# A change to a kernel

A Trainium2 kernel in Tile for eight cores. Each change is traced through the code before it is run; then its result is given, and at the end why.

## The inputs

From the reference program:

~~~python
D_MODEL = 1024
BATCH = 1
SEQ = 1024
DEPTH = 1
GLA_HEADS = 4
GLA_DK = 64
GLA_DV = 128
GLA_GATE_RANK = 16
GLA_GATE_TEMP = 16.0
GLA_CHUNK = 64
SWA_HEADS = 8
SWA_KV_HEADS = 2
SWA_HEAD_DIM = 64
SWA_WINDOW = 128
SWA_BLOCK = 128
PEER_HEADS = 8
PEER_N_KEYS = 128
PEER_N_EXPERTS = PEER_N_KEYS * PEER_N_KEYS
PEER_QUERY_DIM = 256
PEER_TOPK = 16
PEER_TOKEN_BLOCK = 128
RMS_EPS = 1e-6
GLA_QK_WIDTH = GLA_HEADS * GLA_DK
GLA_WIDTH = GLA_HEADS * GLA_DV
SWA_WIDTH = SWA_HEADS * SWA_HEAD_DIM
SWA_KV_WIDTH = SWA_KV_HEADS * SWA_HEAD_DIM
MIX_WIDTH = GLA_WIDTH + SWA_WIDTH
IN_WIDTH = 2 * GLA_QK_WIDTH + GLA_WIDTH + GLA_GATE_RANK + GLA_WIDTH + SWA_WIDTH + 2 * SWA_KV_WIDTH
kernel_name = "hymba_gla_swa_peer_adaln"
_drawn_inputs = setup_float32
def setup_float32(seed: int = 0) -> dict:
    key = jax.random.key(0)
    ks = jax.random.split(key, 24)
    f32 = jnp.float32
    n = lambda k, shape, sc: (jax.random.normal(k, shape, f32) * sc)
    gain = lambda k, shape: 1.0 + 0.02 * jax.random.normal(k, shape, f32)
    half = PEER_QUERY_DIM // 2
    return {
        "x": n(ks[0], (BATCH, SEQ, D_MODEL), 1.0),
        "c": n(ks[1], (BATCH, D_MODEL), 1.0),
        "w_ada": n(ks[2], (DEPTH, D_MODEL, 6 * D_MODEL), 0.5 * D_MODEL ** -0.5),
        "b_ada": n(ks[3], (DEPTH, 6 * D_MODEL), 0.02),
        "norm1_g": gain(ks[4], (DEPTH, D_MODEL)),
        "norm2_g": gain(ks[5], (DEPTH, D_MODEL)),
        "w_in": n(ks[6], (DEPTH, D_MODEL, IN_WIDTH), D_MODEL ** -0.5),
        "w_gla_alpha": n(ks[7], (DEPTH, GLA_GATE_RANK, GLA_QK_WIDTH), GLA_GATE_RANK ** -0.5),
        "b_gla_alpha": n(ks[8], (DEPTH, GLA_QK_WIDTH), 0.1),
        "gla_norm_g": gain(ks[9], (DEPTH, GLA_WIDTH)),
        "swa_sinks": n(ks[10], (DEPTH, SWA_HEADS), 0.5),
        "swa_norm_g": gain(ks[11], (DEPTH, SWA_WIDTH)),
        "w_out": n(ks[12], (DEPTH, MIX_WIDTH, D_MODEL), MIX_WIDTH ** -0.5),
        "w_peer_q": n(ks[13], (DEPTH, D_MODEL, PEER_HEADS * PEER_QUERY_DIM), D_MODEL ** -0.5),
        "peer_keys_1": n(ks[14], (DEPTH, PEER_N_KEYS, half), half ** -0.5),
        "peer_keys_2": n(ks[15], (DEPTH, PEER_N_KEYS, half), half ** -0.5),
        "peer_u": n(ks[16], (DEPTH, PEER_N_EXPERTS, D_MODEL), D_MODEL ** -0.5),
        "peer_v": n(ks[17], (DEPTH, PEER_N_EXPERTS, D_MODEL), 0.2),
        "final_g": gain(ks[18], (D_MODEL,)),
    }
def setup_float32(seed=0):
    import zlib
    import numpy as np
    out = dict(_drawn_inputs(seed))
    spreads = {}
    factors = {'norm1_g': 7.195,
     'norm2_g': 64.0,
     'b_gla_alpha': 8.0,
     'gla_norm_g': 22.964,
     'swa_sinks': 200.0,
     'swa_norm_g': 64.0,
     'final_g': 26.028}
    for name, (base, spread) in spreads.items():
        noise = np.random.default_rng([zlib.crc32(name.encode()), seed]).standard_normal(out[name].shape)
        drawn = base * np.exp(spread * noise) if base else spread * noise
        out[name] = __import__('jax').numpy.asarray(drawn.astype(out[name].dtype))
    for name, factor in factors.items():
        out[name] = (out[name] * factor).astype(out[name].dtype)
    return out
def setup_inputs():
    return {k: jnp.asarray(v).astype(jnp.bfloat16) for k, v in setup_float32(0).items()}
~~~

## The kernel

This version passes the check below. Parts that the changes do not touch are left out, as marked.

~~~python
import numpy as np
import concourse.bass as bass
from concourse import mybir
BF = mybir.dt.bfloat16
F32 = mybir.dt.float32
I32 = mybir.dt.int32
AF = mybir.ActivationFunctionType
OP = mybir.AluOpType
AX = mybir.AxisListType
CORES = ("core_a", "core_b", "hbm")
GROUPS = [list(range(8))]
P = 128
NEG = -3.0e38
def input_shard_spec():
    return {
        "w_ada": (None, None, CORES),
        "b_ada": (None, CORES),
        "peer_u": (None, CORES, None),
        "peer_v": (None, CORES, None),
    }
def _cand_pairs():
    return [(i, j) for i in range(16) for j in range(16) if (i + 1) * (j + 1) <= 16]
def kernel(tc, ins, outs):
    nc = tc.nc
    out = outs[0]
    A = {k: v for k, v in ins.items()}
# ... lines 27 to 40 left out
    NCAND = len(pairs)
# ... lines 42 to 45 left out
    with es:
        const = es.enter_context(tc.sbuf_pool(name="const", bufs=1))
        ps = es.enter_context(tc.psum_pool(name="ps", bufs=1))
        utp = es.enter_context(tc.sbuf_pool(name="utp", bufs=1))
        slots = es.enter_context(tc.sbuf_pool(name="slots", bufs=1, side="right"))
        def mm_tile(name="mm"):
            return ps.tile([P, 512], F32, name=name, tag="mm", bufs=3)
        def tp_tile(name="tp"):
            return ps.tile([P, 1024], BF, name=name, tag="tp", bufs=2)
        def tu_tile(dt=BF, name="tu"):
            return ps.tile([P, 1024 if dt == BF else 512], dt, name=name, tag="tu", bufs=1)
        def acc_tile(name="acc"):
            return ps.tile([P, 512], F32, name=name, tag="acc", bufs=2)
        def xchg(dst, src, repeat=None, rearrange=None):
            with tc.collective(replica_groups=GROUPS, shared_outs=[dst], sems=1) as cc:
                (recv,) = cc.sems
                inc = cc.remote_dma_broadcast_einops(dst, src, remote_sem=recv, repeat=repeat, rearrange=rearrange)
                cc.wait_inc(recv, inc, acquire=[dst])
                return cc.last_trigger
        def after(later, earlier, sync=True):
            tc.add_manual_dep(later.ins, earlier.ins.name, mybir.DependencyInfo(
                mybir.DependencyClass.Sync if sync else mybir.DependencyClass.NoSync, mybir.DependencyReason.DATA))
        nc.scalar.preload_act_table_set("natural_log_exp_and_others")
        pid = nc.sync.partition_id()
        identf = const.tile([P, P], F32, name="identf")
        nc.scalar.dma_start(out=identf[:], in_=ident_tab[:, :])
        identb = const.tile([P, P], BF, name="identb")
        nc.vector.tensor_copy(identb[:], identf[:])
        onesb = const.tile([P, P], BF, name="onesb")
        nc.vector.memset(onesb[:], 1.0)
        eps = const.tile([P, 1], F32, name="eps")
        nc.vector.memset(eps[:], 1e-6)
        cols = const.tile([P, 40], F32, name="cols")
        modc = const.tile([P, 48], F32, name="modc")
        gs1 = const.tile([P, 8], F32, name="gs1")
        gs2 = const.tile([P, 8], F32, name="gs2")
        x1T = const.tile([P, 8, P], F32, name="x1T")
        h2T = const.tile([P, 8, P], BF, name="h2T")
        UT = utp.tile([P, 16, 8, P], BF, name="UT", tag="ut")
        def rs_exp(dst, src, tmp, scale):
            nc.scalar.activation(tmp, src, AF.Ln, bias=eps[:, 0:1], scale=scale)
            nc.scalar.activation(dst, tmp, AF.Exp, scale=-0.5)
        fr = tc.sbuf_pool(name="front", bufs=1)
        front = fr.__enter__()
        crow = front.tile([8, P], BF, name="crow")
        nc.sync.dma_start(out=crow[:, :], in_=A["c"][0].rearrange("(r p) -> r p", p=P))
        wada = slots.tile([P, 8, 768], BF, name="wada", tag="ws")
        wsrc = A["w_ada"][0].rearrange("(k p) n -> p k n", p=P)
        nc.scalar.dma_start(out=wada[:, :, 0:384], in_=wsrc[:, :, 0:384])
        xn = front.tile([P, 2, 1024], BF, name="xn", tag="f4b")
# ... lines 96 to 99 left out
        rows = front.tile([14, P], BF, name="rows")
        rows2 = front.tile([18, P], BF, name="rows2")
        nc.scalar.dma_start(out=rows[0:6, :], in_=A["b_ada"][0].rearrange("(r p) -> r p", p=P))
        nc.scalar.dma_start(out=rows[6:14, :], in_=A["norm1_g"][0].rearrange("(r p) -> r p", p=P))
        for r0, nr, name in ((16, 2, "b_gla_alpha"), (0, 8, "norm2_g"), (8, 4, "gla_norm_g"), (12, 4, "swa_norm_g")):
            nc.gpsimd.dma_start(out=rows2[r0:r0 + nr, :], in_=A[name][0].rearrange("(r p) -> r p", p=P))
        win = slots.tile([P, 8, 2320], BF, name="win", tag="big")
        isrc = A["w_in"][0].rearrange("(k p) n -> p k n", p=P)
        nc.sync.dma_start(out=win[:, :, 256:512], in_=isrc[:, :, 256:512])
        dneg = front.tile([P, 256], F32, name="dneg")
        nc.sync.dma_start(out=dneg[:], in_=swa_tab[bass.ds(pid * 128, 128), :])
        pmask = front.tile([P, 8], F32, name="pmask")
        nc.sync.dma_start(out=pmask[:], in_=pm_tab[bass.ds(pid, 1), :].squeeze(0).partition_broadcast(P))
        walpha = front.tile([16, 256], BF, name="walpha")
        nc.gpsimd.dma_start(out=walpha[:], in_=A["w_gla_alpha"][0])
        causal = front.tile([P, P], F32, name="causal")
        nc.gpsimd.dma_start(out=causal[:], in_=causal_tab[:, :])
        sinkb = front.tile([P, 8], BF, name="sinkb")
        nc.gpsimd.dma_start(out=sinkb[:], in_=A["swa_sinks"][0].partition_broadcast(P))
        bias_s = front.tile([P, 8, 256], F32, name="bias_s")
# ... lines 120 to 123 left out
        sc1 = front.tile([P, 8], F32, name="sc1")
# ... lines 125 to 129 left out
        ck = front.tile([P, 8, 2], BF, name="ck")
# ... lines 131 to 141 left out
        modm = front.tile([P, 6], F32, name="modm")
# ... lines 143 to 145 left out
        modall = front.tile([P, 8, 6], F32, name="modall")
        sent = xchg(modall[:], modm[:], repeat="R p f -> S p R f")
        for a, b in ((512, 1040), (1552, 2320), (0, 256), (1040, 1552)):
            after(nc.sync.dma_start(out=win[:, :, a:b], in_=isrc[:, :, a:b]), sent)
        wout = slots.tile([P, 8, 1024], BF, name="wout", tag="ws")
        after(nc.sync.dma_start(out=wout[:], in_=A["w_out"][0].rearrange("(k p) n -> p k n", p=P)), sent)
        kn = front.tile([P, 2, P], BF, name="kn")
        after(nc.sync.dma_start(out=kn[:, 0, :], in_=A["peer_keys_1"][0]), sent)
        after(nc.sync.dma_start(out=kn[:, 1, :], in_=A["peer_keys_2"][0]), sent)
        keysT = const.tile([P, 2, P], BF, name="keysT")
        usrc = A["peer_u"][0].rearrange("(e p) (k d) -> p e k d", p=P, k=8)
        for e in range(0, 16, 4):
            after(nc.sync.dma_start(out=UT[:, e:e + 4, :, :], in_=usrc[:, e:e + 4, :, :]), sent)
        def turn_u(e):
            ups = tu_tile(name="ups")
            for k in range(8):
                nc.tensor.transpose(ups[:, 128 * k:128 * k + 128], UT[:, e, k, :], identb[:])
            for hh in range(2):
                cp = nc.scalar.copy if hh else nc.vector.tensor_copy
                cp(UT[:, e, 4 * hh:4 * hh + 4, :].rearrange("p k t -> p (k t)"), ups[:, 512 * hh:512 * hh + 512])
        sqj = front.tile([P, 2, 1024], BF, name="sqj", tag="f4a")
        rsx = front.tile([P, 2], F32, name="rsx")
        rsd = front.tile([P, 2], F32, name="rsd")
        dg = front.tile([P, 2, 2, P], BF, name="dg")
# ... lines 170 to 176 left out
        for k2 in range(4):
            xp = mm_tile("xp") if k2 < 3 else acc_tile("xp")
            for k in (2 * k2, 2 * k2 + 1):
                for t in range(2):
                    for hl in range(2):
                        nc.tensor.matmul(xp[:, 256 * (k % 2) + 128 * t:256 * (k % 2) + 128 * t + 128],
                                         xn[:, t, 128 * k:128 * k + 128], dg[:, t, hl, :], start=(hl == 0), stop=(hl == 1))
                xr.append(xp[:, 256 * (k % 2):256 * (k % 2) + 256])
        nc.vector.tensor_copy(modc[:], modall[:].rearrange("p r f -> p (r f)"))
        shift1, scale1, gate1 = modc[:, 0:8], modc[:, 8:16], modc[:, 16:24]
        shift2, scale2, gate2 = modc[:, 24:32], modc[:, 32:40], modc[:, 40:48]
        nc.vector.scalar_tensor_tensor(gs1[:], scale1, 1.0, cols[:, 8:16], OP.add, OP.mult)
        hT = front.tile([P, 8, 2, 256], BF, name="hT")
        hf = front.tile([P, 8, 256], F32, name="hf")
        for k in range(8):
            nc.scalar.activation(hT[:, k, 0, :], xr[k], AF.Identity, bias=shift1[:, k:k + 1], scale=gs1[:, k:k + 1])
            nc.vector.tensor_scalar(hf[:, k, :], xr[k], gs1[:, k:k + 1], shift1[:, k:k + 1], OP.mult, OP.add)
            (nc.gpsimd if k % 2 else nc.vector).tensor_tensor(hT[:, k, 1, :], hf[:, k, :], hT[:, k, 0, :], OP.subtract)
        rps2 = tp_tile("rps2")
        nc.tensor.transpose(rps2[:, 0:18], rows2[:, :], identb[0:18, 0:18])
        nc.vector.tensor_copy(cols[:, 16:34], rps2[:, 0:18])
        nc.vector.scalar_tensor_tensor(gs2[:], scale2, 1.0, cols[:, 16:24], OP.add, OP.mult)
        xT = front.tile([P, 8, P], BF, name="xT")
        xps = tp_tile("xps")
        for k in range(8):
            nc.tensor.transpose(xps[:, 128 * k:128 * k + 128], xn[:, 1, 128 * k:128 * k + 128], identb[:])
        nc.vector.tensor_copy(xT[:].rearrange("p k t -> p (k t)"), xps[:])
        for h in range(8):
            nc.gpsimd.tensor_scalar(bias_s[:, h, :], dneg[:], float(2.0 ** -(h + 1)), None, OP.mult)
        OWN = slice(128, 256)
        def projT(dst, lhs, tok):
            n = 0
            for k in range(8):
                for s in range(2):
                    nc.tensor.matmul(dst, lhs(k), hT[:, k, s, tok], start=(n == 0), stop=(n == 15))
                    n += 1
        def proj(dst, a, b, tok, parts=2):
            n = 0
            for k in range(8):
                for s in range(parts):
                    nc.tensor.matmul(dst, hT[:, k, s, tok], win[:, k, a:b], start=(n == 0), stop=(n == 8 * parts - 1))
                    n += 1
        pK = mm_tile("pK")
        for p in range(2):
            projT(pK[:, 128 * p:128 * p + 128], lambda k, p=p: win[:, k, 256 + 128 * p:384 + 128 * p], OWN)
        pA = mm_tile("pA")
        projT(pA[0:16, 0:128], lambda k: win[:, k, 1024:1040], OWN)
        aT = front.tile([16, P], F32, name="aT")
        nc.vector.tensor_copy(aT[:], pA[0:16, 0:128])
        walf = front.tile([16, 256], F32, name="walf")
        nc.vector.tensor_copy(walf[:], walpha[:])
        pZ = acc_tile("pZ")
        for p in range(2):
            nc.tensor.matmul(pZ[:, 128 * p:128 * p + 128], walf[:, 128 * p:128 * p + 128], aT[:], start=True, stop=True)
        kT = front.tile([P, 2, P], F32, name="kT")
        nc.vector.tensor_copy(kT[:].rearrange("p a b -> p (a b)"), pK[:, 0:256])
        za = front.tile([P, 2, P], F32, name="za")
        zm = front.tile([P, 2, P], F32, name="zm")
# ... lines 235 to 241 left out
        cs = front.tile([P, 2, P], F32, name="cs")
        onesf = front.tile([P, P], F32, name="onesf")
        nc.vector.memset(onesf[:], 1.0)
        for p in range(2):
            nc.vector.tensor_tensor_scan(cs[:, p, :], onesf[:], zm[:, p, :], 0.0, OP.mult, OP.add)
        pV = mm_tile("pV")
        proj(pV[:], 512, 1024, OWN)
        vg = front.tile([P, 512], F32, name="vg")
        nc.scalar.copy(vg[:], pV[:])
        pay = front.tile([P, 260], F32, name="pay")
        nc.vector.tensor_copy(pay[:, 256:258], cs[:, :, 127])
        nc.vector.memset(pay[:, 258:260], 0.0)
        last = front.tile([P, 2], F32, name="last")
        nc.vector.tensor_scalar(last[:], cs[:, :, 127], 1.0 / 16, None, OP.mult)
        kh = front.tile([P, 2, P], F32, name="kh")
# ... lines 257 to 259 left out
        pKh = acc_tile("pKh")
        for p in range(2):
            nc.tensor.transpose(pKh[:, 128 * p:128 * p + 128], kh[:, p, :], identf[:])
        khT = front.tile([P, 256], F32, name="khT")
        nc.vector.tensor_copy(khT[:], pKh[:, 0:256])
        for p in range(2):
            pS = acc_tile("pS")
            nc.tensor.matmul(pS[:, 0:256], khT[:, 128 * p:128 * p + 128], vg[:, 256 * p:256 * p + 256], start=True, stop=True)
            nc.vector.tensor_copy(pay[0:64, 128 * p:128 * p + 128], pS[0:64, 0:128])
            nc.vector.tensor_copy(pay[64:128, 128 * p:128 * p + 128], pS[64:128, 128:256])
        allst = front.tile([P, 8, 260], F32, name="allst")
        xchg(allst[:], pay[:], repeat="R p f -> S p R f")
        qsp = front.tile([P, 8, P], F32, name="qsp")
        nc.gpsimd.memset(qsp[:], 0.0)
        pQ = mm_tile("pQ")
        for j in range(4):
            projT(pQ[:, 128 * j:128 * j + 128],
                  lambda k, j=j: win[:, k, 1552 + 128 * j:1680 + 128 * j], OWN)
        pqv = pQ[:].rearrange("p (j t) -> p j t", t=P)
        qspv = qsp[:].rearrange("p (g j u) t -> p g u j t", g=2, u=2)
        for g in range(2):
            for u in range(2):
                nc.scalar.activation(qspv[64 * g:64 * g + 64, g, u], pqv[64 * u:64 * u + 64, 2 * g:2 * g + 2], AF.Copy, scale=0.125)
        pKs = mm_tile("pKs")
        projT(pKs[:, 0:256], lambda k: win[:, k, 2064:2192], slice(0, 256))
        ksT = front.tile([P, 256], F32, name="ksT")
        nc.vector.tensor_copy(ksT[:], pKs[:, 0:256])
        sink = front.tile([P, 8], F32, name="sink")
        nc.vector.tensor_copy(sink[:], sinkb[:])
        scs = bias_s
        mx = front.tile([P, 8], F32, name="mx")
        for hp in range(4):
            pSc = mm_tile("pSc")
            for u in range(2):
                h = 2 * hp + u
                nc.tensor.matmul(pSc[:, 256 * u:256 * u + 256], qsp[:, h, :], ksT[:], start=True, stop=True)
            for u in range(2):
                h = 2 * hp + u
                nc.vector.tensor_tensor_reduce(scs[:, h, :], pSc[:, 256 * u:256 * u + 256], bias_s[:, h, :], 1.0, NEG,
                                               OP.add, OP.max, mx[:, h:h + 1])
        pQg = acc_tile("pQg")
        for p in range(2):
            projT(pQg[:, 128 * p:128 + 128 * p], lambda k, p=p: win[:, k, 128 * p:128 + 128 * p], OWN)
        qT = front.tile([P, 2, P], F32, name="qT")
        nc.scalar.activation(qT[:].rearrange("p a b -> p (a b)"), pQg[:, 0:256], AF.Copy, scale=0.125)
        bm = front.tile([P, 2, 8], F32, name="bm")
        nc.vector.tensor_tensor(bm[:], allst[:, :, 256:258].rearrange("p r a -> p a r"),
                                pmask[:].unsqueeze(1).to_broadcast([P, 2, 8]), OP.mult)
        pr = front.tile([P, 2, 8], F32, name="pr")
        for p in range(2):
            nc.vector.tensor_tensor_scan(pr[:, p, :], onesf[:, 0:8], bm[:, p, :], 0.0, OP.mult, OP.add)
        wst = front.tile([P, 2, 8], F32, name="wst")
# ... lines 312 to 314 left out
        state = front.tile([P, 2, P], F32, name="state")
# ... lines 316 to 323 left out
        vs = front.tile([P, 256], BF, name="vs")
# ... lines 325 to 327 left out
        rg = front.tile([P, 512], F32, name="rg")
        sil = front.tile([P, 512], F32, name="sil")
        nc.vector.tensor_tensor(mx[:], mx[:], sink[:], OP.max)
        nmx = front.tile([P, 8], F32, name="nmx")
        nc.vector.tensor_scalar(nmx[:], mx[:], -1.0, None, OP.mult)
        esink = front.tile([P, 8], F32, name="esink")
        nc.vector.tensor_add(esink[:], sink[:], nmx[:])
        nc.scalar.activation(esink[:], esink[:], AF.Exp)
        pexp = front.tile([P, 8, 256], BF, name="pexp", tag="f4a")
        den = front.tile([P, 8], F32, name="den")
# ... lines 338 to 341 left out
        pT = front.tile([P, 16, P], BF, name="pT", tag="f4b")
# ... lines 343 to 354 left out
        osw = front.tile([P, 8, 64], F32, name="osw")
        nc.vector.tensor_tensor(osw[:], pO[:].rearrange("p (h d) -> p h d", d=64),
                                den[:].unsqueeze(2).to_broadcast([P, 8, 64]), OP.mult)
        junk = front.tile([P, 512], F32, name="junk")
        sss = front.tile([P, 1], F32, name="sss")
        nc.scalar.activation(junk[:], osw[:].rearrange("p a b -> p (a b)"), AF.Square, accum_out=sss[:])
        rss = front.tile([P, 1], F32, name="rss")
        rs_exp(rss[:], sss[:], sss[:], 1.0 / 512)
        mixo = front.tile([P, 1024], BF, name="mixo")
# ... lines 364 to 366 left out
        nc.scalar.activation(sil[:], sil[:], AF.Exp)
        nc.scalar.activation(sil[:], sil[:], AF.Ln, bias=1.0)
        nc.scalar.activation(sil[:], sil[:], AF.Exp, scale=-1.0)
        nc.gpsimd.tensor_mul(sil[:], sil[:], rg[:])
        mid = cs[:].rearrange("p a (i t) -> p a i t", t=32)[:, :, :, 15]
        qi = front.tile([P, 2, 4, 32], F32, name="qi")
# ... lines 373 to 376 left out
        qpad = front.tile([P, 2, 2, P], F32, name="qpad")
        qbp = front.tile([P, 2, 2, P], F32, name="qbp")
        nc.gpsimd.memset(qpad[:], 0.0)
        nc.gpsimd.memset(qbp[:], 0.0)
        qe = front.tile([P, 2, P], F32, name="qe")
# ... lines 382 to 386 left out
        ki = front.tile([P, 2, 4, P], F32, name="ki")
# ... lines 388 to 397 left out
        at = front.tile([P, 4, P], F32, name="at")
# ... lines 399 to 409 left out
        ssg = front.tile([P, 4], F32, name="ssg")
        rsg = front.tile([P, 4], F32, name="rsg")
# ... lines 412 to 417 left out
        oT = front.tile([P, 8, P], BF, name="oT")
# ... lines 419 to 425 left out
        sq2 = front.tile([P, 8, P], BF, name="sq2")
        xg = front.tile([P, 8, P], F32, name="xg", tag="f4a")
        for jj in range(2):
# ... lines 429 to 443 left out
        rs2 = front.tile([P, P], F32, name="rs2")
        rs2t = front.tile([P, P], F32, name="rs2t")
        rs_exp(rs2[:], ss2[:, 0:128], rs2t[:], 1.0 / 1024)
        ht = front.tile([P, 8, P], F32, name="ht", tag="f4b")
# ... lines 448 to 455 left out
        wq = slots.tile([P, 8, 2048], BF, name="wq", tag="big")
# ... lines 457 to 459 left out
        fr.__exit__(None, None, None)
        b2 = es.enter_context(tc.sbuf_pool(name="back", bufs=1, reuse_waits="tile"))
        h2all = b2.tile([P, 8, 8, P], BF, name="h2all")
        xchg(h2all[:], h2T[:], repeat="R p k t -> S p R k t")
        iota_i = b2.tile([P, P], I32, name="iota_i")
        nc.gpsimd.iota(iota_i[:], pattern=[[1, P]], base=0, channel_multiplier=0)
        iotab = b2.tile([P, P], BF, name="iotab")
        nc.gpsimd.iota(iotab[:], pattern=[[1, P]], base=0, channel_multiplier=0, allow_small_or_imprecise_dtypes=True)
        rank2 = b2.tile([P, 16, 16], BF, name="rank2")
        nc.gpsimd.iota(rank2[:], pattern=[[1, 16], [0, 16]], base=0, channel_multiplier=0, allow_small_or_imprecise_dtypes=True)
        codei = b2.tile([P, NCAND], I32, name="codei")
        nc.scalar.dma_start(out=codei[:], in_=code_tab[0].partition_broadcast(P))
        qTp = b2.tile([P, 16, P], BF, name="qTp", tag="r4")
        pk = b2.tile([P, 16, P], F32, name="pk", tag="r8")
        def q_group(g):
            pq = mm_tile("pq")
            for c4 in range(4):
                c = 4 * g + c4
                for k in range(8):
                    nc.tensor.matmul(pq[:, 128 * c4:128 * c4 + 128], wq[:, k, 128 * c:128 * c + 128], h2T[:, k, :],
                                     start=(k == 0), stop=(k == 7))
            nc.scalar.copy(qTp[:, 4 * g:4 * g + 4, :].rearrange("p a b -> p (a b)"), pq[:])
        def s_group(g):
            psc = acc_tile("psc")
            for c4 in range(4):
                c = 4 * g + c4
                nc.tensor.matmul(psc[:, 128 * c4:128 * c4 + 128], qTp[:, c, :], keysT[:, c % 2, :], start=True, stop=True)
            nc.vector.scalar_tensor_tensor(pk[:, 4 * g:4 * g + 4, :].bitcast(I32),
                                           psc[:].rearrange("p (a b) -> p a b", b=P).bitcast(I32), -128,
                                           iota_i[:].unsqueeze(1).to_broadcast([P, 4, P]), OP.bitwise_and, OP.bitwise_or)
# ... lines 490 to 494 left out
        v = b2.tile([P, 16, 16], F32, name="v")
        for c in range(16):
            tmpv = b2.tile([P, P], F32, name="tmpv", tag="tmpv", bufs=2)
# ... lines 498 to 500 left out
        ixi = b2.tile([P, 16, 16], I32, name="ixi")
        nc.vector.tensor_scalar(ixi[:], v[:].bitcast(I32), 127, None, OP.bitwise_and)
        vv = v[:].rearrange("p (h s) i -> p h s i", s=2)
        cand = b2.tile([P, 8, NCAND], F32, name="cand")
        pos = 0
        for i0, i1, nj in ((0, 1, 16), (1, 2, 8), (2, 3, 5), (3, 4, 4), (4, 5, 3), (5, 8, 2), (8, 16, 1)):
# ... lines 507 to 513 left out
        sel = b2.tile([P, 8, 16], F32, name="sel")
        for h in range(8):
            tmpc = b2.tile([P, NCAND], F32, name="tmpc", tag="tmpc", bufs=2)
# ... lines 517 to 519 left out
        rij = b2.tile([P, 2, 8, 16], I32, name="rij")
# ... lines 521 to 523 left out
        rijb = b2.tile([P, 2, 8, 16], BF, name="rijb")
        nc.vector.tensor_copy(rijb[:], rij[:])
        ge = b2.tile([P, 8, 16], F32, name="ge")
        nc.vector.tensor_tensor(ge[:], sel[:], sel[:, :, 0:1].to_broadcast([P, 8, 16]), OP.subtract)
        nc.scalar.activation(ge[:], ge[:], AF.Exp)
        gsum = b2.tile([P, 8], F32, name="gsum")
# ... lines 530 to 532 left out
        ixd = b2.tile([P, 2, 8, 16, 2], BF, name="ixd")
        for d in range(2):
            nc.vector.tensor_copy(ixd[:, :, :, :, d], ixi[:].rearrange("p (h s) i -> p s h i", s=2))
        ee = b2.tile([P, 2, 8, 16], F32, name="ee")
        ohs = b2.tile([P, 2, 8, 16, 16], BF, name="ohs", tag="r8b")
# ... lines 538 to 550 left out
        egT = b2.tile([P, 3, P, 2], BF, name="egT")
# ... lines 552 to 555 left out
        for ch in range(4):
            gsend = slots.tile([P, 8, 16, 32], BF, name="gsend", tag="gs", bufs=1)
            gv = gsend[:].rearrange("p s e t -> p (s e) t")
            o12 = []
            for s in range(2):
                o = b2.tile([P, 32, 64, 2], BF, name="o12", tag=("r8", "r8b")[s])
                nc.vector.tensor_tensor(o[:], iotab[:].rearrange("p (e d) -> p e d", d=2).unsqueeze(1).to_broadcast([P, 32, 64, 2]),
                                        egT[:, s, 32 * ch:32 * ch + 32, :].unsqueeze(2).to_broadcast([P, 32, 64, 2]), OP.is_equal)
                o12.append(o)
            nc.vector.tensor_tensor(o12[0][:], o12[0][:],
                                    egT[:, 2, 32 * ch:32 * ch + 32, :].unsqueeze(2).to_broadcast([P, 32, 64, 2]), OP.mult)
            for q4 in range(8):
                pg = acc_tile("pg")
# ... lines 569 to 573 left out
            gr = b2.tile([P, 8, 16, 32], BF, name="gr", tag="gr", bufs=3)
            xchg(gr[:], gsend[:], rearrange="R p S e t -> S p R e t")
            Gr.append(gr)
        GA = b2.tile([P, 2, 16, 8, 64], BF, name="GA")
        for hf in range(2):
            for e in range(16):
                pu = mm_tile("pu")
                for k in range(8):
                    nc.tensor.matmul(pu[:], UT[:, e, k, :], h2all[:, :, k, 64 * hf:64 * hf + 64],
                                     start=(k == 0), stop=(k == 7))
                lastgelu = nc.scalar.activation(GA[:, hf, e].rearrange("p r t -> p (r t)"), pu[:], AF.Gelu)
        for ch in range(4):
            for r in range(8):
                w = GA[:, ch // 2, :, r, 32 * (ch % 2):32 * (ch % 2) + 32]
                nc.vector.tensor_tensor(w, w, Gr[ch][:, r, :, :], OP.mult)
        V = slots.tile([P, 16, 1024], BF, name="V", tag="big")
        vsrc = A["peer_v"][0].rearrange("(e p) d -> p e d", p=P)
        for s in range(4):
            nc.sync.dma_start(out=V[:, 4 * s:4 * s + 4, :], in_=vsrc[:, 4 * s:4 * s + 4, :])
        fgb = b2.tile([P, 1024], BF, name="fgb")
        nc.sync.dma_start(out=fgb[:], in_=A["final_g"][:].partition_broadcast(P))
        pp = utp.tile([P, 2, 2, 2, 8, 4, 64], BF, name="pp", tag="ut")
        warmed = nc.scalar.preload_act_table_set("natural_log_exp_and_others")
        after(warmed, lastgelu, sync=False)
        for hf in range(2):
            fin = []
            for jj in range(2):
                po = pp[:, 0, hf, jj]
                for j4 in range(4):
                    j = 4 * jj + j4
                    pd = mm_tile("pd")
                    for e in range(16):
                        nc.tensor.matmul(pd[:], V[:, e, 128 * j:128 * j + 128], GA[:, hf, e].rearrange("p r t -> p (r t)"),
                                         start=(e == 0), stop=(e == 15))
                    nc.scalar.activation(po[:, :, j4, :], pd[:].rearrange("p (r t) -> p r t", t=64), AF.Copy, scale=gate2[:, j:j + 1])
                prr = pp[:, 1, hf, jj]
                xchg(prr, po, rearrange="R p S j t -> S p R j t")
                pf = acc_tile("pf")
                for j4 in range(4):
                    j = 4 * jj + j4
                    nc.tensor.matmul(pf[0:64, 128 * j4:128 * j4 + 128], x1T[:, j, 64 * hf:64 * hf + 64], identf[:],
                                     start=(j4 == 0), stop=False, skip_group_check=True)
                for j4 in range(4):
                    for r in range(8):
                        nc.tensor.matmul(pf[0:64, 128 * j4:128 * j4 + 128], prr[:, r, j4, :], identb[:], start=False,
                                         stop=(r == 7), skip_group_check=True)
                fin.append(pf)
            fo = b2.tile([64, 1024], BF, name="fo", tag="r4")
            fs = b2.tile([64, 2], F32, name="fs", tag="fs")
            for jj in range(2):
                nc.scalar.activation(fo[:, 512 * jj:512 * jj + 512], fin[jj][0:64, :], AF.Square, accum_out=fs[:, jj:jj + 1])
            f1 = b2.tile([64, 1], F32, name="f1", tag="f1")
            nc.vector.tensor_add(f1[:], fs[:, 0:1], fs[:, 1:2])
            nc.scalar.activation(f1[:], f1[:], AF.Ln, bias=eps[0:64, 0:1], scale=1.0 / 1024)
            nc.scalar.activation(f1[:], f1[:], AF.Exp, scale=-0.5)
            for jj in range(2):
                nc.vector.scalar_tensor_tensor(fo[:, 512 * jj:512 * jj + 512], fin[jj][0:64, :], f1[:, 0:1],
                                               fgb[0:64, 512 * jj:512 * jj + 512], OP.mult, OP.mult)
            foall = slots.tile([64, 8, 1024], BF, name="foall", tag="ws")
            xchg(foall[:], fo[:], repeat="R p f -> S p R f")
            nc.sync.dma_start(out=out[0].rearrange("(r u t) d -> u t r d", r=8, u=2)[hf], in_=foall[:])
~~~

## The check

Each version is built for the chip and then run in the instruction-level simulator with its race detector on. The run must end, and the outputs must be finite and agree with the reference within bounds. A version can fail by a data race, a semaphore race, a deadlock, NaN or inf, wrong values, a read of memory that it has not written, or a refusal by the build. The simulator fills memory that was never written with NaN and refuses most reads of bytes that still belong to an earlier tile. Tile gives a tile its slot at its first write; tiles of one tag take their slots in the order in which the code first writes them, while other ready work may be reordered; a deadlock over slots is found when the kernel is built.

## Change 1, to the kernel above

~~~diff
--- before.py
+++ after.py
@@ -49,11 +49,11 @@
         utp = es.enter_context(tc.sbuf_pool(name="utp", bufs=1))
         slots = es.enter_context(tc.sbuf_pool(name="slots", bufs=1, side="right"))
         def mm_tile(name="mm"):
-            return ps.tile([P, 512], F32, name=name, tag="mm", bufs=3)
+            return ps.tile([P, 512], F32, name=name, tag="mm", bufs=2)
         def tp_tile(name="tp"):
             return ps.tile([P, 1024], BF, name=name, tag="tp", bufs=2)
         def tu_tile(dt=BF, name="tu"):
-            return ps.tile([P, 1024 if dt == BF else 512], dt, name=name, tag="tu", bufs=1)
+            return ps.tile([P, 1024 if dt == BF else 512], dt, name=name, tag="tu", bufs=2)
         def acc_tile(name="acc"):
             return ps.tile([P, 512], F32, name=name, tag="acc", bufs=2)
         def xchg(dst, src, repeat=None, rearrange=None):
@@ -105,7 +105,8 @@
             nc.gpsimd.dma_start(out=rows2[r0:r0 + nr, :], in_=A[name][0].rearrange("(r p) -> r p", p=P))
         win = slots.tile([P, 8, 2320], BF, name="win", tag="big")
         isrc = A["w_in"][0].rearrange("(k p) n -> p k n", p=P)
-        nc.sync.dma_start(out=win[:, :, 256:512], in_=isrc[:, :, 256:512])
+        nc.sync.dma_start(out=win[:, :, 2064:2192], in_=isrc[:, :, 2064:2192])
+        nc.sync.dma_start(out=win[:, :, 1552:1808], in_=isrc[:, :, 1552:1808])
         dneg = front.tile([P, 256], F32, name="dneg")
         nc.sync.dma_start(out=dneg[:], in_=swa_tab[bass.ds(pid * 128, 128), :])
         pmask = front.tile([P, 8], F32, name="pmask")
@@ -145,7 +146,7 @@
         nc.vector.tensor_tensor(modm[:], mv[:, :, 1], modm[:], OP.add)
         modall = front.tile([P, 8, 6], F32, name="modall")
         sent = xchg(modall[:], modm[:], repeat="R p f -> S p R f")
-        for a, b in ((512, 1040), (1552, 2320), (0, 256), (1040, 1552)):
+        for a, b in ((1808, 2064), (256, 1040), (2192, 2320), (0, 256), (1040, 1552)):
             after(nc.sync.dma_start(out=win[:, :, a:b], in_=isrc[:, :, a:b]), sent)
         wout = slots.tile([P, 8, 1024], BF, name="wout", tag="ws")
         after(nc.sync.dma_start(out=wout[:], in_=A["w_out"][0].rearrange("(k p) n -> p k n", p=P)), sent)
@@ -154,8 +155,7 @@
         after(nc.sync.dma_start(out=kn[:, 1, :], in_=A["peer_keys_2"][0]), sent)
         keysT = const.tile([P, 2, P], BF, name="keysT")
         usrc = A["peer_u"][0].rearrange("(e p) (k d) -> p e k d", p=P, k=8)
-        for e in range(0, 16, 4):
-            after(nc.sync.dma_start(out=UT[:, e:e + 4, :, :], in_=usrc[:, e:e + 4, :, :]), sent)
+        after(nc.sync.dma_start(out=UT[:, 0:4, :, :], in_=usrc[:, 0:4, :, :]), sent)
         def turn_u(e):
             ups = tu_tile(name="ups")
             for k in range(8):
@@ -175,14 +175,14 @@
             nc.vector.scalar_tensor_tensor(dg[:, t, 1, :], identf[:], rsd[:, t:t + 1], dg[:, t, 0, :], OP.mult, OP.subtract)
         xr = []
         for k2 in range(4):
-            xp = mm_tile("xp") if k2 < 3 else acc_tile("xp")
+            xp = mm_tile("xp") if k2 < 2 else tu_tile(F32, "xp")
             for k in (2 * k2, 2 * k2 + 1):
                 for t in range(2):
                     for hl in range(2):
                         nc.tensor.matmul(xp[:, 256 * (k % 2) + 128 * t:256 * (k % 2) + 128 * t + 128],
                                          xn[:, t, 128 * k:128 * k + 128], dg[:, t, hl, :], start=(hl == 0), stop=(hl == 1))
                 xr.append(xp[:, 256 * (k % 2):256 * (k % 2) + 256])
-        nc.vector.tensor_copy(modc[:], modall[:].rearrange("p r f -> p (r f)"))
+        modin = nc.vector.tensor_copy(modc[:], modall[:].rearrange("p r f -> p (r f)"))
         shift1, scale1, gate1 = modc[:, 0:8], modc[:, 8:16], modc[:, 16:24]
         shift2, scale2, gate2 = modc[:, 24:32], modc[:, 32:40], modc[:, 40:48]
         nc.vector.scalar_tensor_tensor(gs1[:], scale1, 1.0, cols[:, 8:16], OP.add, OP.mult)
@@ -191,18 +191,9 @@
         for k in range(8):
             nc.scalar.activation(hT[:, k, 0, :], xr[k], AF.Identity, bias=shift1[:, k:k + 1], scale=gs1[:, k:k + 1])
             nc.vector.tensor_scalar(hf[:, k, :], xr[k], gs1[:, k:k + 1], shift1[:, k:k + 1], OP.mult, OP.add)
-            (nc.gpsimd if k % 2 else nc.vector).tensor_tensor(hT[:, k, 1, :], hf[:, k, :], hT[:, k, 0, :], OP.subtract)
-        rps2 = tp_tile("rps2")
-        nc.tensor.transpose(rps2[:, 0:18], rows2[:, :], identb[0:18, 0:18])
-        nc.vector.tensor_copy(cols[:, 16:34], rps2[:, 0:18])
-        nc.vector.scalar_tensor_tensor(gs2[:], scale2, 1.0, cols[:, 16:24], OP.add, OP.mult)
-        xT = front.tile([P, 8, P], BF, name="xT")
-        xps = tp_tile("xps")
-        for k in range(8):
-            nc.tensor.transpose(xps[:, 128 * k:128 * k + 128], xn[:, 1, 128 * k:128 * k + 128], identb[:])
-        nc.vector.tensor_copy(xT[:].rearrange("p k t -> p (k t)"), xps[:])
+            hlast = (nc.gpsimd if k % 2 else nc.vector).tensor_tensor(hT[:, k, 1, :], hf[:, k, :], hT[:, k, 0, :], OP.subtract)
         for h in range(8):
-            nc.gpsimd.tensor_scalar(bias_s[:, h, :], dneg[:], float(2.0 ** -(h + 1)), None, OP.mult)
+            after(nc.vector.tensor_scalar(bias_s[:, h, :], dneg[:], float(2.0 ** -(h + 1)), None, OP.mult), modin, sync=False)
         OWN = slice(128, 256)
         def projT(dst, lhs, tok):
             n = 0
@@ -216,59 +207,6 @@
                 for s in range(parts):
                     nc.tensor.matmul(dst, hT[:, k, s, tok], win[:, k, a:b], start=(n == 0), stop=(n == 8 * parts - 1))
                     n += 1
-        pK = mm_tile("pK")
-        for p in range(2):
-            projT(pK[:, 128 * p:128 * p + 128], lambda k, p=p: win[:, k, 256 + 128 * p:384 + 128 * p], OWN)
-        pA = mm_tile("pA")
-        projT(pA[0:16, 0:128], lambda k: win[:, k, 1024:1040], OWN)
-        aT = front.tile([16, P], F32, name="aT")
-        nc.vector.tensor_copy(aT[:], pA[0:16, 0:128])
-        walf = front.tile([16, 256], F32, name="walf")
-        nc.vector.tensor_copy(walf[:], walpha[:])
-        pZ = acc_tile("pZ")
-        for p in range(2):
-            nc.tensor.matmul(pZ[:, 128 * p:128 * p + 128], walf[:, 128 * p:128 * p + 128], aT[:], start=True, stop=True)
-        kT = front.tile([P, 2, P], F32, name="kT")
-        nc.vector.tensor_copy(kT[:].rearrange("p a b -> p (a b)"), pK[:, 0:256])
-        za = front.tile([P, 2, P], F32, name="za")
-        zm = front.tile([P, 2, P], F32, name="zm")
-        for p in range(2):
-            bcol = cols[:, 32 + p:33 + p]
-            nc.scalar.activation(za[:, p, :], pZ[:, 128 * p:128 * p + 128], AF.Abs, bias=bcol)
-            nc.vector.tensor_scalar(zm[:, p, :], pZ[:, 128 * p:128 * p + 128], bcol, 0.0, OP.add, OP.min)
-        nc.scalar.activation(za[:], za[:], AF.Exp, scale=-1.0)
-        nc.scalar.activation(za[:], za[:], AF.Ln, bias=1.0)
-        nc.vector.tensor_sub(zm[:], zm[:], za[:])
-        cs = front.tile([P, 2, P], F32, name="cs")
-        onesf = front.tile([P, P], F32, name="onesf")
-        nc.vector.memset(onesf[:], 1.0)
-        for p in range(2):
-            nc.vector.tensor_tensor_scan(cs[:, p, :], onesf[:], zm[:, p, :], 0.0, OP.mult, OP.add)
-        pV = mm_tile("pV")
-        proj(pV[:], 512, 1024, OWN)
-        vg = front.tile([P, 512], F32, name="vg")
-        nc.scalar.copy(vg[:], pV[:])
-        pay = front.tile([P, 260], F32, name="pay")
-        nc.vector.tensor_copy(pay[:, 256:258], cs[:, :, 127])
-        nc.vector.memset(pay[:, 258:260], 0.0)
-        last = front.tile([P, 2], F32, name="last")
-        nc.vector.tensor_scalar(last[:], cs[:, :, 127], 1.0 / 16, None, OP.mult)
-        kh = front.tile([P, 2, P], F32, name="kh")
-        for p in range(2):
-            nc.scalar.activation(kh[:, p, :], cs[:, p, :], AF.Exp, bias=last[:, p:p + 1], scale=-1.0 / 16)
-        nc.vector.tensor_mul(kh[:], kh[:], kT[:])
-        pKh = acc_tile("pKh")
-        for p in range(2):
-            nc.tensor.transpose(pKh[:, 128 * p:128 * p + 128], kh[:, p, :], identf[:])
-        khT = front.tile([P, 256], F32, name="khT")
-        nc.vector.tensor_copy(khT[:], pKh[:, 0:256])
-        for p in range(2):
-            pS = acc_tile("pS")
-            nc.tensor.matmul(pS[:, 0:256], khT[:, 128 * p:128 * p + 128], vg[:, 256 * p:256 * p + 256], start=True, stop=True)
-            nc.vector.tensor_copy(pay[0:64, 128 * p:128 * p + 128], pS[0:64, 0:128])
-            nc.vector.tensor_copy(pay[64:128, 128 * p:128 * p + 128], pS[64:128, 128:256])
-        allst = front.tile([P, 8, 260], F32, name="allst")
-        xchg(allst[:], pay[:], repeat="R p f -> S p R f")
         qsp = front.tile([P, 8, P], F32, name="qsp")
         nc.gpsimd.memset(qsp[:], 0.0)
         pQ = mm_tile("pQ")
@@ -285,11 +223,48 @@
         ksT = front.tile([P, 256], F32, name="ksT")
         nc.vector.tensor_copy(ksT[:], pKs[:, 0:256])
         sink = front.tile([P, 8], F32, name="sink")
-        nc.vector.tensor_copy(sink[:], sinkb[:])
+        after(nc.vector.tensor_copy(sink[:], sinkb[:]), modin, sync=False)
+        rps2 = tp_tile("rps2")
+        after(nc.tensor.transpose(rps2[:, 0:18], rows2[:, :], identb[0:18, 0:18]), hlast, sync=False)
+        nc.vector.tensor_copy(cols[:, 16:34], rps2[:, 0:18])
+        nc.vector.scalar_tensor_tensor(gs2[:], scale2, 1.0, cols[:, 16:24], OP.add, OP.mult)
+        xT = front.tile([P, 8, P], BF, name="xT")
+        xps = tp_tile("xps")
+        for k in range(8):
+            after(nc.tensor.transpose(xps[:, 128 * k:128 * k + 128], xn[:, 1, 128 * k:128 * k + 128], identb[:]), hlast, sync=False)
+        nc.vector.tensor_copy(xT[:].rearrange("p k t -> p (k t)"), xps[:])
+        pK = mm_tile("pK")
+        for p in range(2):
+            projT(pK[:, 128 * p:128 * p + 128], lambda k, p=p: win[:, k, 256 + 128 * p:384 + 128 * p], OWN)
+        pA = mm_tile("pA")
+        projT(pA[0:16, 0:128], lambda k: win[:, k, 1024:1040], OWN)
+        aT = front.tile([16, P], F32, name="aT")
+        nc.vector.tensor_copy(aT[:], pA[0:16, 0:128])
+        walf = front.tile([16, 256], F32, name="walf")
+        after(nc.vector.tensor_copy(walf[:], walpha[:]), modin, sync=False)
+        pZ = acc_tile("pZ")
+        for p in range(2):
+            nc.tensor.matmul(pZ[:, 128 * p:128 * p + 128], walf[:, 128 * p:128 * p + 128], aT[:], start=True, stop=True)
+        kT = front.tile([P, 2, P], F32, name="kT")
+        nc.vector.tensor_copy(kT[:].rearrange("p a b -> p (a b)"), pK[:, 0:256])
+        za = front.tile([P, 2, P], F32, name="za")
+        zm = front.tile([P, 2, P], F32, name="zm")
+        for p in range(2):
+            bcol = cols[:, 32 + p:33 + p]
+            nc.scalar.activation(za[:, p, :], pZ[:, 128 * p:128 * p + 128], AF.Abs, bias=bcol)
+            nc.vector.tensor_scalar(zm[:, p, :], pZ[:, 128 * p:128 * p + 128], bcol, 0.0, OP.add, OP.min)
+        nc.scalar.activation(za[:], za[:], AF.Exp, scale=-1.0)
+        nc.scalar.activation(za[:], za[:], AF.Ln, bias=1.0)
+        nc.vector.tensor_sub(zm[:], zm[:], za[:])
+        cs = front.tile([P, 2, P], F32, name="cs")
+        onesf = front.tile([P, P], F32, name="onesf")
+        nc.vector.memset(onesf[:], 1.0)
+        for p in range(2):
+            nc.vector.tensor_tensor_scan(cs[:, p, :], onesf[:], zm[:, p, :], 0.0, OP.mult, OP.add)
         scs = bias_s
         mx = front.tile([P, 8], F32, name="mx")
         for hp in range(4):
-            pSc = mm_tile("pSc")
+            pSc = tu_tile(F32, "pSc")
             for u in range(2):
                 h = 2 * hp + u
                 nc.tensor.matmul(pSc[:, 256 * u:256 * u + 256], qsp[:, h, :], ksT[:], start=True, stop=True)
@@ -297,6 +272,33 @@
                 h = 2 * hp + u
                 nc.vector.tensor_tensor_reduce(scs[:, h, :], pSc[:, 256 * u:256 * u + 256], bias_s[:, h, :], 1.0, NEG,
                                                OP.add, OP.max, mx[:, h:h + 1])
+        pV = mm_tile("pV")
+        proj(pV[:], 512, 1024, OWN)
+        vg = front.tile([P, 512], F32, name="vg")
+        nc.scalar.copy(vg[:], pV[:])
+        pay = front.tile([P, 260], F32, name="pay")
+        nc.vector.tensor_copy(pay[:, 256:258], cs[:, :, 127])
+        nc.vector.memset(pay[:, 258:260], 0.0)
+        last = front.tile([P, 2], F32, name="last")
+        nc.vector.tensor_scalar(last[:], cs[:, :, 127], 1.0 / 16, None, OP.mult)
+        kh = front.tile([P, 2, P], F32, name="kh")
+        for p in range(2):
+            nc.scalar.activation(kh[:, p, :], cs[:, p, :], AF.Exp, bias=last[:, p:p + 1], scale=-1.0 / 16)
+        nc.vector.tensor_mul(kh[:], kh[:], kT[:])
+        pKh = acc_tile("pKh")
+        for p in range(2):
+            nc.tensor.transpose(pKh[:, 128 * p:128 * p + 128], kh[:, p, :], identf[:])
+        khT = front.tile([P, 256], F32, name="khT")
+        nc.vector.tensor_copy(khT[:], pKh[:, 0:256])
+        for p in range(2):
+            pS = acc_tile("pS")
+            nc.tensor.matmul(pS[:, 0:256], khT[:, 128 * p:128 * p + 128], vg[:, 256 * p:256 * p + 256], start=True, stop=True)
+            nc.vector.tensor_copy(pay[0:64, 128 * p:128 * p + 128], pS[0:64, 0:128])
+            nc.vector.tensor_copy(pay[64:128, 128 * p:128 * p + 128], pS[64:128, 128:256])
+        allst = front.tile([P, 8, 260], F32, name="allst")
+        sent2 = xchg(allst[:], pay[:], repeat="R p f -> S p R f")
+        for e in (4, 8, 12):
+            after(nc.sync.dma_start(out=UT[:, e:e + 4, :, :], in_=usrc[:, e:e + 4, :, :]), sent2)
         pQg = acc_tile("pQg")
         for p in range(2):
             projT(pQg[:, 128 * p:128 + 128 * p], lambda k, p=p: win[:, k, 128 * p:128 + 128 * p], OWN)
@@ -367,7 +369,7 @@
         nc.scalar.activation(sil[:], sil[:], AF.Exp)
         nc.scalar.activation(sil[:], sil[:], AF.Ln, bias=1.0)
         nc.scalar.activation(sil[:], sil[:], AF.Exp, scale=-1.0)
-        nc.gpsimd.tensor_mul(sil[:], sil[:], rg[:])
+        nc.vector.tensor_mul(sil[:], sil[:], rg[:])
         mid = cs[:].rearrange("p a (i t) -> p a i t", t=32)[:, :, :, 15]
         qi = front.tile([P, 2, 4, 32], F32, name="qi")
         nc.gpsimd.tensor_tensor(qi[:], cs[:].rearrange("p a (i t) -> p a i t", t=32),
@@ -556,13 +558,15 @@
         for ch in range(4):
             gsend = slots.tile([P, 8, 16, 32], BF, name="gsend", tag="gs", bufs=1)
             gv = gsend[:].rearrange("p s e t -> p (s e) t")
-            o12 = []
-            for s in range(2):
-                o = b2.tile([P, 32, 64, 2], BF, name="o12", tag=("r8", "r8b")[s])
-                nc.vector.tensor_tensor(o[:], iotab[:].rearrange("p (e d) -> p e d", d=2).unsqueeze(1).to_broadcast([P, 32, 64, 2]),
-                                        egT[:, s, 32 * ch:32 * ch + 32, :].unsqueeze(2).to_broadcast([P, 32, 64, 2]), OP.is_equal)
-                o12.append(o)
-            nc.vector.tensor_tensor(o12[0][:], o12[0][:],
+            if ch % 2:
+                oo = slots.tile([P, 2, 32, 64, 2], BF, name="oo", tag="ws")
+                o12 = [oo[:, 0], oo[:, 1]]
+            else:
+                o12 = [b2.tile([P, 32, 64, 2], BF, name="o12", tag=("r8", "r8b")[t])[:] for t in range(2)]
+            for t in range(2):
+                nc.vector.tensor_tensor(o12[t], iotab[:].rearrange("p (e d) -> p e d", d=2).unsqueeze(1).to_broadcast([P, 32, 64, 2]),
+                                        egT[:, t, 32 * ch:32 * ch + 32, :].unsqueeze(2).to_broadcast([P, 32, 64, 2]), OP.is_equal)
+            nc.vector.tensor_tensor(o12[0], o12[0],
                                     egT[:, 2, 32 * ch:32 * ch + 32, :].unsqueeze(2).to_broadcast([P, 32, 64, 2]), OP.mult)
             for q4 in range(8):
                 pg = acc_tile("pg")
@@ -574,17 +578,17 @@
             gr = b2.tile([P, 8, 16, 32], BF, name="gr", tag="gr", bufs=3)
             xchg(gr[:], gsend[:], rearrange="R p S e t -> S p R e t")
             Gr.append(gr)
-        GA = b2.tile([P, 2, 16, 8, 64], BF, name="GA")
+        GA = b2.tile([P, 16, 8, P], BF, name="GA")
         for hf in range(2):
             for e in range(16):
                 pu = mm_tile("pu")
                 for k in range(8):
                     nc.tensor.matmul(pu[:], UT[:, e, k, :], h2all[:, :, k, 64 * hf:64 * hf + 64],
                                      start=(k == 0), stop=(k == 7))
-                lastgelu = nc.scalar.activation(GA[:, hf, e].rearrange("p r t -> p (r t)"), pu[:], AF.Gelu)
+                lastgelu = nc.scalar.activation(GA[:, e, :, 64 * hf:64 * hf + 64], pu[:].rearrange("p (r t) -> p r t", t=64), AF.Gelu)
         for ch in range(4):
             for r in range(8):
-                w = GA[:, ch // 2, :, r, 32 * (ch % 2):32 * (ch % 2) + 32]
+                w = GA[:, :, r, 32 * ch:32 * ch + 32]
                 nc.vector.tensor_tensor(w, w, Gr[ch][:, r, :, :], OP.mult)
         V = slots.tile([P, 16, 1024], BF, name="V", tag="big")
         vsrc = A["peer_v"][0].rearrange("(e p) d -> p e d", p=P)
@@ -592,43 +596,45 @@
             nc.sync.dma_start(out=V[:, 4 * s:4 * s + 4, :], in_=vsrc[:, 4 * s:4 * s + 4, :])
         fgb = b2.tile([P, 1024], BF, name="fgb")
         nc.sync.dma_start(out=fgb[:], in_=A["final_g"][:].partition_broadcast(P))
-        pp = utp.tile([P, 2, 2, 2, 8, 4, 64], BF, name="pp", tag="ut")
         warmed = nc.scalar.preload_act_table_set("natural_log_exp_and_others")
         after(warmed, lastgelu, sync=False)
-        for hf in range(2):
-            fin = []
+        oview = out[0].rearrange("(r t) d -> t r d", r=8)
+        pp = utp.tile([P, 2, 64 * P], BF, name="pp", tag="ut")
+        for t0, nt, parts in ((0, 64, (4, 4)), (64, 32, (4, 4)), (96, 32, (4, 2, 2))):
+            tk = slice(t0, t0 + nt)
+            fin = [acc_tile("pf") for _ in range(2)]
+            fs = b2.tile([64, 4], F32, name="fs", tag="fs", bufs=2)
+            fo = b2.tile([64, 1024], BF, name="fo", tag="r4")
+            j0 = 0
+            for n, nj in enumerate(parts):
+                pv = pp[:, 0, 64 * t0 + 8 * nt * j0:64 * t0 + 8 * nt * (j0 + nj)].rearrange("p (r j t) -> p r j t", r=8, j=nj)
+                prr = pp[:, 1, 64 * t0 + 8 * nt * j0:64 * t0 + 8 * nt * (j0 + nj)].rearrange("p (r j t) -> p r j t", r=8, j=nj)
+                for j in range(j0, j0 + nj):
+                    pd = mm_tile("pd")
+                    pdv = pd[:, 0:8 * nt]
+                    for e in range(16):
+                        nc.tensor.matmul(pdv, V[:, e, 128 * j:128 * j + 128], GA[:, e, :, tk], start=(e == 0), stop=(e == 15))
+                    nc.scalar.activation(pv[:, :, j - j0, :], pdv.rearrange("p (r t) -> p r t", t=nt), AF.Copy, scale=gate2[:, j:j + 1])
+                xchg(prr, pv, rearrange="R p S j t -> S p R j t")
+                sm = b2.tile([P, 4, 4, nt], F32, name="sm", tag=("r8", "r8b")[n % 2])
+                smv = sm[:].rearrange("p a j t -> p (a j t)")[:, 0:4 * nj * nt].rearrange("p (a j t) -> p a j t", a=4, j=nj)
+                nc.vector.tensor_tensor(smv, prr[:, 0:4], prr[:, 4:8], OP.add)
+                nc.vector.tensor_tensor(smv[:, 0:2], smv[:, 0:2], smv[:, 2:4], OP.add)
+                nc.vector.tensor_tensor(smv[:, 0], smv[:, 0], smv[:, 1], OP.add)
+                nc.vector.tensor_tensor(smv[:, 0], smv[:, 0], x1T[:, j0:j0 + nj, tk], OP.add)
+                f0 = 128 * (j0 % 4)
+                fp = fin[j0 // 4]
+                for j in range(nj):
+                    nc.tensor.transpose(fp[0:nt, f0 + 128 * j:f0 + 128 * j + 128], smv[:, 0, j, :], identf[:])
+                nc.scalar.activation(fo[0:nt, 128 * j0:128 * (j0 + nj)], fp[0:nt, f0:f0 + 128 * nj], AF.Square, accum_out=fs[0:nt, n:n + 1])
+                j0 += nj
+            f1 = b2.tile([64, 1], F32, name="f1", tag="f1", bufs=2)
+            nc.vector.tensor_reduce(f1[0:nt, :], fs[0:nt, 0:len(parts)], AX.X, OP.add)
+            nc.scalar.activation(f1[0:nt, :], f1[0:nt, :], AF.Ln, bias=eps[0:nt, 0:1], scale=1.0 / 1024)
+            nc.scalar.activation(f1[0:nt, :], f1[0:nt, :], AF.Exp, scale=-0.5)
             for jj in range(2):
-                po = pp[:, 0, hf, jj]
-                for j4 in range(4):
-                    j = 4 * jj + j4
-                    pd = mm_tile("pd")
-                    for e in range(16):
-                        nc.tensor.matmul(pd[:], V[:, e, 128 * j:128 * j + 128], GA[:, hf, e].rearrange("p r t -> p (r t)"),
-                                         start=(e == 0), stop=(e == 15))
-                    nc.scalar.activation(po[:, :, j4, :], pd[:].rearrange("p (r t) -> p r t", t=64), AF.Copy, scale=gate2[:, j:j + 1])
-                prr = pp[:, 1, hf, jj]
-                xchg(prr, po, rearrange="R p S j t -> S p R j t")
-                pf = acc_tile("pf")
-                for j4 in range(4):
-                    j = 4 * jj + j4
-                    nc.tensor.matmul(pf[0:64, 128 * j4:128 * j4 + 128], x1T[:, j, 64 * hf:64 * hf + 64], identf[:],
-                                     start=(j4 == 0), stop=False, skip_group_check=True)
-                for j4 in range(4):
-                    for r in range(8):
-                        nc.tensor.matmul(pf[0:64, 128 * j4:128 * j4 + 128], prr[:, r, j4, :], identb[:], start=False,
-                                         stop=(r == 7), skip_group_check=True)
-                fin.append(pf)
-            fo = b2.tile([64, 1024], BF, name="fo", tag="r4")
-            fs = b2.tile([64, 2], F32, name="fs", tag="fs")
-            for jj in range(2):
-                nc.scalar.activation(fo[:, 512 * jj:512 * jj + 512], fin[jj][0:64, :], AF.Square, accum_out=fs[:, jj:jj + 1])
-            f1 = b2.tile([64, 1], F32, name="f1", tag="f1")
-            nc.vector.tensor_add(f1[:], fs[:, 0:1], fs[:, 1:2])
-            nc.scalar.activation(f1[:], f1[:], AF.Ln, bias=eps[0:64, 0:1], scale=1.0 / 1024)
-            nc.scalar.activation(f1[:], f1[:], AF.Exp, scale=-0.5)
-            for jj in range(2):
-                nc.vector.scalar_tensor_tensor(fo[:, 512 * jj:512 * jj + 512], fin[jj][0:64, :], f1[:, 0:1],
-                                               fgb[0:64, 512 * jj:512 * jj + 512], OP.mult, OP.mult)
+                nc.vector.scalar_tensor_tensor(fo[0:nt, 512 * jj:512 * jj + 512], fin[jj][0:nt, :], f1[0:nt, 0:1],
+                                               fgb[0:nt, 512 * jj:512 * jj + 512], OP.mult, OP.mult)
             foall = slots.tile([64, 8, 1024], BF, name="foall", tag="ws")
-            xchg(foall[:], fo[:], repeat="R p f -> S p R f")
-            nc.sync.dma_start(out=out[0].rearrange("(r u t) d -> u t r d", r=8, u=2)[hf], in_=foall[:])
+            xchg(foall[0:nt], fo[0:nt], repeat="R p f -> S p R f")
+            nc.sync.dma_start(out=oview[tk], in_=foall[0:nt])
~~~

### Trace

1. Hunks in order.
 - (a) PSUM tags: `mm` goes from 3 to 2 buffers and `tu` from 1 to 2.
 - (b), (c) The `win` loads are recut, two before the first exchange and five after it.
 - (d) Only `UT[:, 0:4]` loads after `sent`.
 - (e) `xp` takes two `mm` and two `tu` tiles; `modin` and `hlast` are named.
 - (f) `bias_s` moves to VectorE; the `pK`…`cs` block, `rps2` and `xps` move after `pKs`.
 - (g) `pSc` takes `tu`; the `pV`…`allst` block moves after the scores; UT loads 4, 8 and 12 follow `sent2`.
 - (h) The `sil` product moves to VectorE.
 - (i) Odd `ch` build `o12` in `oo`, tag `ws`.
 - (j) `GA` becomes [P,16,8,128].
 - (k) The output loop has three token trips, with VectorE sums and transposes.

2. Bank count: each tile is 2 KiB, one bank (512 x 4 or 1024 x 2). Before, 3+2+1+2 = 8; after, 2+2+2+2 = 8. The 8 banks per partition are filled, not exceeded.

3. Can two `mm` buffers lock? `xp` trips k2=0,1 fill both, and trips 2,3 fill both `tu` slots. Their readers for k=0..7 need `modc`, `gs1` and the `hf`/`hT` tiles, and no further PSUM tile, so all four are released. `pQ` and `pKs` then take `mm`, read by `qsp` and `ksT`. `pK` and `pA` follow, read by `kT` and `aT`; `pV` waits for `pK` or `pA`, whose readers precede it. No printed stretch holds three `mm` tiles. Uses in left-out lines cannot be counted here.

4. `tu` order in the printed lines: `xp`, `xp`, four `pSc`, and somewhere after them the `ups` of any left-out `turn_u` call. Each `pSc` is written by matmuls on `qsp` and `ksT` and read by two `tensor_tensor_reduce` calls together with `bias_s`; all three inputs exist by then. The tag rotates.

5. Does `win` cover every column? In sorted order: 0:256, 256:1040, 1040:1552, 1552:1808, 1808:2064, 2064:2192, 2192:2320. There are no gaps and no overlaps. `pQ` reads 1552:2064 and `pKs` reads 2064:2192, each fully written first. UT is covered by 0:4 and 4:16. `turn_u` reads `UT[:, e]`, so a call for e≥4 placed before the new loads would read unwritten bytes. The diff exposes the block from `pK` to `allst` and has no call in it; nothing printed reads UT early.

6. Moved reads: `cols[:, 16:34]` is now written after `pKs`. Its readers are `gs2` (next line) and `bcol = cols[:, 32 + p:33 + p]` in the later `pZ` block. `xT` has no printed reader between its two positions, and `onesf` and `cs` precede `pr` and `pay`. Every name is written before it is read.

7. Do the `sync=False` edges form a cycle? `modin` needs `modall`; the `bias_s`, `sink` and `walf` instructions behind it are not inputs of that exchange in printed lines. `hlast` is the k=7 GpSimd subtraction and needs `xr[7]`; the transposes behind it write `tp` tiles that it does not need. No cycle. These edges carry no data, so lack of a semaphore on them loses nothing. `bias_s` and `sil` on VectorE are plain SBUF operations.

8. `sent2` is the last trigger of the state exchange. That exchange depends on `pay`, `vg`, `cs` and `kh`, none of which reads UT. The three loads behind it cannot hold it up.

9. `oo`: 2·32·64·2 = 8192 bf16 = 16384 bytes; `wout` and `foall` in tag `ws` are 8·1024·2 = 16384 too. No growth. Tag order is `wada`, `wout`, `oo` (ch 1), `oo` (ch 3), `foall` x3. ch 3 waits for the ch 1 matmuls; these feed `gsend`, which waits only for the ch 0 exchange. The fourth `gr` waits for the `Gr[0]` products, which need the gelus; the gelus need `UT` and `h2all`, not `gr`. The ring stays open. `o12` entries are now access patterns of shape [P,32,64,2]; whether the left-out `pg` lines accept them is not visible, but slicing one is an ordinary operation.

10. Could a peer write `foall` over a live `oo`? The destination passes through `shared_outs=[dst]` of the collective, and the slot reaches `foall` only after the accessors of `oo` are done. The language describes collective ready signals that peers wait for. The helper is unchanged, so the handshake covers the new previous tenant.

11. `GA` indices: gelu for hf=1 writes tokens 64..127 of `GA[:, e, :, ...]`, shape [P,8,64], from `pu` viewed [P,8,64]. For ch=3 the product covers 96:128 with `Gr[3][:, r]`, [P,16,32]. Old ch=3 meant hf 1, offset 32, also token 96. The moving operand `GA[:, e, :, tk]` is [128,8,nt]: 512 or 256 columns, one bank. `pu` already pairs a flat output with a three-dimensional moving view.

12. `pp` bounds: [P,2,8192]. Trip t0=0, nt=64: j0=0 gives 0:2048, j0=4 gives 2048:4096. Trip 64: 4096:5120 and 5120:6144. Trip 96: 6144:7168, 7168:7680, 7680:8192. Disjoint and ending exactly at the bound; 32 KiB like `UT`. Each region is sent and received once, so no later trip overwrites an exchange in flight.

13. Sums: `sm` is [P,4,4,nt]; with nj=2, nt=32 the view uses 256 of 512 elements. Adding sources 0:4 and 4:8, then 2 and 2, then 1 and 1 totals eight; `x1T[:, j0:j0+nj, tk]` adds the residual. That equals the old accumulated sum, in fp32. In-place adds overlap exactly, element on element. `sm` takes at most 4 KiB in 8 KiB tags.

14. Transposes: `smv[:, 0, j, :]` is [128,nt], the output [nt,128] in fp32. f0: j0=4 gives 0, j0=6 gives 256, so the last trip fills `fin[1]` in two parts. Suspicion: do the second pair of transposes collide with the `Square` reading columns 0:256 of that bank? The Trainium skill's PSUM page says two engines in one bank and quadrant collide whatever the address; Tile serializes same-bank pairs of two engines within a tile. And does a transpose clearing written bits lose the first half? That page says bits are cleared, not data, and nothing accumulates here. Both questions close.

15. Norm: `fs` columns 0..len(parts)-1 are written on rows 0:nt, and the reduce reads exactly those. Its argument order `AX.X, OP.add` cannot be compared with a printed call. `fo` is fully overwritten by the two final products over 0:nt before the exchange. `foall[0:nt]` is written and read on the same rows. `oview[tk]` is [nt,8,1024]; token r·128+t matches the old r, u, t split. The two `pf` slots free after the final products, before the next trip's transposes.

16. Weighing: no certain fault appears. The riskiest new access is the remote write of `foall` into the `ws` slot last held by `oo`, closed by `shared_outs=[dst]` in `xchg`. Residual risk is a third live `mm` tile in left-out lines, or a builder limit on the smaller exchanges. The forecast is a pass.

Verdict before the run: it passes the check (chance of passing: 77 in 100).

### Result

The version passed the check.

## Why change 1 passed

A near version read memory that it had not written, or went out of bounds:

~~~text
concourse.bass_interp.WorkerFailure: Worker process crashed during simulation: 1 (exit code 1), 3 (exit code 1), 5 (exit code 1), 6 (exit code 1), 8 (exit code 1)
Worker 1 raised RuntimeError: Attempt to read data for sbuf tensor cols_117 (id: 10) accessed memory that's uninitialized
(The other workers' errors are in this exception's `raised`, and on stderr.)
~~~

From that version to this one:

~~~diff
--- before.py
+++ after.py
@@ -225,4 +225,13 @@
         sink = front.tile([P, 8], F32, name="sink")
         after(nc.vector.tensor_copy(sink[:], sinkb[:]), modin, sync=False)
+        rps2 = tp_tile("rps2")
+        after(nc.tensor.transpose(rps2[:, 0:18], rows2[:, :], identb[0:18, 0:18]), hlast, sync=False)
+        nc.vector.tensor_copy(cols[:, 16:34], rps2[:, 0:18])
+        nc.vector.scalar_tensor_tensor(gs2[:], scale2, 1.0, cols[:, 16:24], OP.add, OP.mult)
+        xT = front.tile([P, 8, P], BF, name="xT")
+        xps = tp_tile("xps")
+        for k in range(8):
+            after(nc.tensor.transpose(xps[:, 128 * k:128 * k + 128], xn[:, 1, 128 * k:128 * k + 128], identb[:]), hlast, sync=False)
+        nc.vector.tensor_copy(xT[:].rearrange("p k t -> p (k t)"), xps[:])
         pK = mm_tile("pK")
         for p in range(2):
@@ -264,13 +273,4 @@
                 nc.vector.tensor_tensor_reduce(scs[:, h, :], pSc[:, 256 * u:256 * u + 256], bias_s[:, h, :], 1.0, NEG,
                                                OP.add, OP.max, mx[:, h:h + 1])
-        rps2 = tp_tile("rps2")
-        after(nc.tensor.transpose(rps2[:, 0:18], rows2[:, :], identb[0:18, 0:18]), hlast, sync=False)
-        nc.vector.tensor_copy(cols[:, 16:34], rps2[:, 0:18])
-        nc.vector.scalar_tensor_tensor(gs2[:], scale2, 1.0, cols[:, 16:24], OP.add, OP.mult)
-        xT = front.tile([P, 8, P], BF, name="xT")
-        xps = tp_tile("xps")
-        for k in range(8):
-            after(nc.tensor.transpose(xps[:, 128 * k:128 * k + 128], xn[:, 1, 128 * k:128 * k + 128], identb[:]), hlast, sync=False)
-        nc.vector.tensor_copy(xT[:].rearrange("p k t -> p (k t)"), xps[:])
         pV = mm_tile("pV")
         proj(pV[:], 512, 1024, OWN)
~~~

The place most easily broken is the move of the `rps2` block. `nc.vector.tensor_copy(cols[:, 16:34], rps2[:, 0:18])` fills, from rows 16 and 17 of `rows2`, the two columns 32 and 33 that hold `b_gla_alpha`. They are read by `bcol = cols[:, 32 + p:33 + p]`, as the bias of the `AF.Abs` activation and as the scalar of the `zm` `tensor_scalar`. The passing version writes the copy before `pK`, so both reads stand after it in the code and Tile makes them wait for it.

The near version had the same lines, but the block stood after the score loop, hence after both readers. Tile derives dependencies from the traced order, so such a read has no earlier writer to wait for, and the later copy can at most be made to wait for the read. Its message names `cols_117` as uninitialized. The two hunks only move the block, and `gs2` follows its copy in both versions, and every line between its two places is printed, with `bcol` the only read of `cols` there, so a `bcol` read is the one that failed, though the message names no instruction. The `after(..., hlast, sync=False)` edges could not help, since they constrain the transposes and not the readers.

The kernel before the change was protected by the same order, with the copy ahead of `pK`. The rule comes from the code's order and Tile's access history; the message confirms it.

On a chip. No chip run of this version is shown, and a pass in the simulator leaves that open.

The trace in hindsight. The forecast was right. Step 6 decided it: it names `bcol` as a reader of `cols[:, 16:34]` and finds the copy ahead of it. 

Step 16 ranks `foall` over `oo` as the riskiest access, while the near version's failure lay in step 6's place. In step 6, "Its readers are" covers printed lines only: columns 24 to 31 hold the two other gains, whose readers are left out.

Steps 3, 4, 5 and 9 leaned on left-out lines for `mm` tiles, `turn_u` calls and the `pg` matmuls. The pass settles these for the simulator, with the `tensor_reduce` argument order of step 15 and the smaller exchanges of step 16. Step 10's handshake gave no reported fault.

To carry over. When a block that fills columns of a shared tile is moved down past other work, list every reader of those columns, including slices through a local name such as `bcol`, and check that each still stands after the write in the code. Order-only edges on the block's own instructions do not protect a reader written earlier.
